# A change to a kernel

A Trainium2 kernel in raw Bass. Each change is traced through the code before it is run; then its result is given, and at the end why.

## The inputs

From the reference program:

~~~python
D_MODEL = 1024
BATCH = 1
SEQ = 128
DEPTH = 1
DEC_BATCH = 1
DEC_SEQ = 1024
PAST_LEN = 128
GRID_W = 64
RWKV_HEADS = 8
RWKV_HEAD_DIM = 64
RWKV_WIDTH = RWKV_HEADS * RWKV_HEAD_DIM
DECAY_LORA = 64
ICLR_LORA = 64
GATE_LORA = 128
N_DIRS = 2
FOURIER_GROUPS = 4
FOURIER_GROUP_DIM = 128
FOURIER_WIDTH = FOURIER_GROUPS * FOURIER_GROUP_DIM
N_BRANCHES = 2
D_FF = 2816
N_MOD = 9
NORM_EPS = 1e-6
GN_EPS = 64e-5
OFF_WD = 3 * RWKV_WIDTH
OFF_AD = OFF_WD + N_DIRS * DECAY_LORA
OFF_GD = OFF_AD + N_DIRS * ICLR_LORA
OFF_F = OFF_GD + GATE_LORA
OFF_GATE = OFF_F + FOURIER_WIDTH
PROJ_W = OFF_GATE + N_BRANCHES * D_MODEL
kernel_name = "hybrid_rwkv7_fnet_macaron_diffusion_step"
_drawn_inputs = setup_inputs
def setup_inputs(seed: int = 0) -> dict:
    key = jax.random.key(seed)
    ks = iter(jax.random.split(key, 40))
    nrm = lambda shape, s: jax.random.normal(next(ks), shape, jnp.float32) * s
    L, D = DEPTH, D_MODEL
    st_shape = (DEC_BATCH, DEPTH, RWKV_HEADS, RWKV_HEAD_DIM, RWKV_HEAD_DIM)
    conv = nrm((L, 3, 3 * RWKV_WIDTH), 0.2)
    conv = conv.at[:, 1].add(1.0)
    return {
        "x_prompt": nrm((BATCH, SEQ, D), 1.0),
        "x_sample": nrm((DEC_BATCH, DEC_SEQ, D), 1.0),
        "state_rwkv_fwd": nrm(st_shape, 0.5),
        "state_rwkv_bwd": nrm(st_shape, 0.5),
        "c": nrm((DEC_BATCH, D), 1.0),
        "c_ctx": nrm((D,), 1.0),
        "ada_w": nrm((L, D, N_MOD * D), 0.5 * D ** -0.5),
        "ada_b": nrm((L, N_MOD * D), 0.01),
        "norm_w": 1.0 + nrm((L, 3, D), 0.02),
        "ffn1_w13": nrm((L, D, 2 * D_FF), D ** -0.5),
        "ffn1_w2": nrm((L, D_FF, D), D_FF ** -0.5),
        "ffn2_w13": nrm((L, D, 2 * D_FF), D ** -0.5),
        "ffn2_w2": nrm((L, D_FF, D), D_FF ** -0.5),
        "w_in": nrm((L, D, PROJ_W), D ** -0.5),
        "gate_b": nrm((L, N_BRANCHES, D), 0.1),
        "conv_rkv": conv,
        "w0": nrm((L, N_DIRS, RWKV_WIDTH), 2.0) - 2.0,
        "w_up": nrm((L, N_DIRS, DECAY_LORA, RWKV_WIDTH), 0.5 * DECAY_LORA ** -0.5),
        "a0": nrm((L, N_DIRS, RWKV_WIDTH), 0.5),
        "a_up": nrm((L, N_DIRS, ICLR_LORA, RWKV_WIDTH), 0.5 * ICLR_LORA ** -0.5),
        "g_up": nrm((L, GATE_LORA, RWKV_WIDTH), GATE_LORA ** -0.5),
        "k_k": 0.85 + nrm((L, RWKV_WIDTH), 0.1),
        "k_a": 1.0 + nrm((L, RWKV_WIDTH), 0.1),
        "r_k": nrm((L, RWKV_HEADS, RWKV_HEAD_DIM), 0.1),
        "lnx_w": 1.0 + nrm((L, RWKV_WIDTH), 0.02),
        "lnx_b": nrm((L, RWKV_WIDTH), 0.02),
        "w_o_rwkv": nrm((L, RWKV_WIDTH, D), RWKV_WIDTH ** -0.5),
        "w_fourier": nrm((L, FOURIER_WIDTH, D), FOURIER_WIDTH ** -0.5),
        "w_out": nrm((L, D, D), D ** -0.5),
        "final_norm": 1.0 + nrm((D,), 0.02),
    }
def setup_inputs(seed=0):
    import zlib
    import numpy as np
    out = dict(_drawn_inputs(seed))
    spreads = {}
    factors = {'state_rwkv_fwd': 8.0,
     'state_rwkv_bwd': 8.0,
     'gate_b': 7.455,
     'lnx_w': 8.0,
     'lnx_b': 8.0,
     'final_norm': 2.932}
    for name, (base, spread) in spreads.items():
        noise = np.random.default_rng([zlib.crc32(name.encode()), seed]).standard_normal(out[name].shape)
        drawn = base * np.exp(spread * noise) if base else spread * noise
        out[name] = __import__('jax').numpy.asarray(drawn.astype(out[name].dtype))
    for name, factor in factors.items():
        out[name] = (out[name] * factor).astype(out[name].dtype)
    return out
~~~

## The kernel

This version passes the check below. Parts that the changes do not touch are left out, as marked.

~~~python
from contextlib import ExitStack, contextmanager
import numpy as np
import concourse.bass as bass
from concourse import mybir
ALU = mybir.AluOpType
ACT = mybir.ActivationFunctionType
F32 = mybir.dt.float32
F32R = mybir.dt.float32r
P = 128
D = 1024
KT = D // P
T_CTX = 128
T_LAT = 1024
T = T_CTX + T_LAT
CH = 384
NC = T // CH
F_TILES = 2816 // P
HEADS, HD = 8, 64
W = HEADS * HD
CT = W // P
CK = 64
FG, FD = 4, 128
LORA = 64
NTT = T // P
# ... lines 25 to 28 left out
J_WD, J_AD, J_GD, J_F, J_GATE = 12, 13, 14, 15, 19
J_END = 35
# ... lines 31 to 42 left out
class Kit:
# ... lines 44 to 50 left out
        self.gate = self.resident("gate", [P, 3, KT, 2])
        self.ones = self.resident("ones", [P, P])
        self.eps = self.resident("eps", [P, 2])
# ... lines 54 to 56 left out
    def sem(self, name):
        s = self.nc.alloc_semaphore(name)
        self.stage_sems.append(s)
        return s
# ... lines 61 to 66 left out
    def col(self, name, i=0, n=1):
        a = PACK[name][0]
        return self.vec[:, a + i:a + i + n]
# ... lines 70 to 98 left out
class Roots:
    SQ = 3
    def __init__(self, kit, ctx, tag, prev, banks, n_inv):
        self.kit, self.nc, self.prev, self.banks, self.n_inv = kit, kit.nc, prev, banks, n_inv
        buf = lambda name, shape: ctx.enter_context(kit.nc.sbuf_tensor(f"{name}_{tag}", shape, F32))
# ... lines 104 to 108 left out
    def at(self, buf, k, c):
        return buf[:, k, c * CH:(c + 1) * CH]
# ... lines 111 to 114 left out
    def square(self, eng, owner, c, i):
# ... lines 116 to 136 left out
    def root(self, act, c):
# ... lines 138 to 140 left out
    def reciprocal(self, dve, c):
        inv = self.inv[:, c % self.n_inv]
        dve.wait_ge(self.rms_ready, c + 1)
        self.nc.vector.reciprocal(inv, inv).then_inc(self.inv_ready, 1)
        dve.wait_ge(self.inv_ready, c + 1)
class Following(Roots):
    opens = False
    def __init__(self, kit, ctx, n, h_hi, h_lo, prev, banks):
        super().__init__(kit, ctx, f"n{n}", prev, banks, 2)
        self.n, self.h_hi, self.h_lo = n, h_hi, h_lo
        buf = lambda name, shape: ctx.enter_context(kit.nc.sbuf_tensor(f"{name}_n{n}", shape, F32))
# ... lines 152 to 154 left out
        self.xn_ready, self.hi_ready = kit.sem(f"xn_ready_n{n}"), kit.sem(f"hi_ready_n{n}")
        self.full_ready = [kit.sem(f"full_ready_{o}_n{n}") for o in ("act", "pool")]
        self.h_ready = [kit.sem(f"h_ready_{o}_n{n}") for o in ("pool", "dve")]
    def wait_ready(self, pe, c):
        for odd in range(2):
            pe.wait_ge(self.h_ready[odd], KT // 2 * (c + 1))
    def affine(self, c, k, cond):
        return (self.kit.scale[:, self.n, k, cond:cond + 1], self.kit.mod[:, 3 * self.n, k, cond:cond + 1])
    def full_free(self, eng, m):
        if m >= DEEP:
            eng.wait_ge(self.h_ready[(m - DEEP) % 2], (m - DEEP) // 2 + 1)
    def scaled(self, dve, m):
# ... lines 167 to 170 left out
        self.nc.vector.tensor_tensor(self.xn[m % DEEP], self.at(self.kit.x, k, c), self.inv[:, c % 2], ALU.mult)\
            .then_inc(self.xn_ready, 1)
    def low(self, eng, m):
# ... lines 174 to 180 stand in the diff
        for d in range(4):
            add(1, d)
# ... lines 183 to 186 left out
        self.reciprocal(dve, 0)
        add(1, 6)
        add(1, 7)
        for m in range(3):
            self.scaled(dve, m)
            add(2, m)
        add(2, 3)
        self.scaled(dve, 3)
        self.low(dve, 1)
        self.scaled(dve, 4)
        self.scaled(dve, 5)
        self.low(dve, 3)
        add(2, 4)
        self.scaled(dve, 6)
        add(2, 5)
        self.low(dve, 5)
        self.scaled(dve, 7)
# ... lines 204 to 218 stand in the diff
        act.wait_ge(self.xn_ready, m + 1)
        for cond, a, b in segments(c):
            scale, shift = self.affine(c, k, cond)
# ... lines 222 to 224 left out
        if m % 2 == 0:
            self.full_free(act, m)
            for cond, a, b in segments(c):
                scale, shift = self.affine(c, k, cond)
# ... lines 229 to 231 left out
    def scalar(self, act, first_high):
# ... lines 233 to 251 left out
        for m in range(KT, NC * KT):
            if m == KT + 3:
                act.wait_ge(self.xn_ready, KT)
                self.root(act, 2)
            self.high(act, m)
    def odd_full(self, pool, m):
        c, k = divmod(m, KT)
        pool.wait_ge(self.xn_ready, m + 1)
        self.full_free(pool, m)
        for cond, a, b in segments(c):
            ins = self.nc.gpsimd.tensor_scalar(self.full[m % DEEP][:, a:b], self.xn[m % DEEP][:, a:b],
                                               *self.affine(c, k, cond), ALU.mult, ALU.add)
        ins.then_inc(self.full_ready[1], 1)
    def pool(self, pool):
        for i in range(4):
            self.square(pool, 1, 0, i)
        for i in range(3):
            self.square(pool, 1, 1, i)
# ... lines 270 to 276 stand in the diff
            if m in (3, 5, 6, 7):
                self.square(pool, 1, 2, (3, 5, 6, 7).index(m))
    def tensor(self, pe):
        self.stats(pe, 2)
class Opening:
# ... lines 282 to 288 left out
    def __init__(self, kit, ctx, scratch, tag):
        nc = kit.nc
        self.nc = nc
        with ExitStack() as before:
            self.first = before.enter_context(nc.sbuf_tensor("ada_first", [P, 2, 4, 2, D], F32))
# ... lines 294 to 298 left out
        self.kit, self.n, self.h_hi, self.h_lo = kit, 0, h_hi, h_lo
        buf = lambda name, shape: scratch.enter_context(nc.sbuf_tensor(f"{name}_n0", shape, F32))
# ... lines 301 to 316 left out
        self.S = {q: kit.sem(q) for q in names}
# ... lines 318 to 320 left out
    def at(self, buf, k, c):
        return buf[:, k, c * CH:(c + 1) * CH]
# ... lines 323 to 335 left out
        kit = self.kit
# ... lines 337 to 412 left out
    def scalar(self, act, split_weights):
        nc, kit, S = self.nc, self.kit, self.S
# ... lines 415 to 421 left out
        def root(c):
# ... lines 423 to 444 left out
        nc, kit, S = self.nc, self.kit, self.S
# ... lines 446 to 479 left out
        S = self.S
# ... lines 481 to 502 left out
        nc, kit = self.nc, self.kit
# ... lines 504 to 509 left out
        kit = self.kit
# ... lines 511 to 524 left out
    def vector(self, dve, split_weights):
        nc, kit, S = self.nc, self.kit, self.S
        def low(m):
            c, k = divmod(m, KT)
            dve.wait_ge(self.hi_ready, m + 1)
            dve.wait_ge(self.full_ready, m + 1)
            nc.vector.tensor_tensor(self.at(self.h_lo, k, c), self.full[m % DEEP],
                                    self.at(self.h_hi, k, c).bitcast(F32), ALU.subtract).then_inc(self.h_ready, 1)
# ... lines 533 to 538 left out
        def normed(m):
            c, k = divmod(m, KT)
            if m >= DEEP:
                dve.wait_ge(self.hi_ready, m - DEEP + 1)
                dve.wait_ge(self.full_ready, m - DEEP + 1)
            nc.vector.tensor_tensor(self.xn[m % DEEP], self.at(kit.x, k, c), self.inv[:, c], ALU.mult)\
                .then_inc(self.xn_ready, 1)
# ... lines 546 to 556 left out
def hidden_stage(kit, tag, tiles, ku, w_up, w_down, norm, moving, combine, gate, prev=None, after=None):
# ... lines 558 to 571 left out
    part = Part()
    part.tiles, part.pairs, part.up_done, part.x_added, part.g_ready, part.w_ready = \
        tiles, pairs, up_done, x_added, g_ready, w_ready
    with ExitStack() as ctx:
        buf = lambda name, shape, dt=F32: ctx.enter_context(nc.sbuf_tensor(f"{name}_{tag}", shape, dt))
# ... lines 577 to 652 left out
        def scalar(act):
            def high(q, f, slot, pair, first):
# ... lines 655 to 661 left out
            def step(i, par, c, early, last):
# ... lines 663 to 697 left out
        def low(dve, q, f, slot):
            dve.wait_ge(w_hi_ready[q], f + 1)
            nc.vector.tensor_tensor(wlo[q][:, slot], raw_of(q, slot), whi[q][:, slot].bitcast(F32),
                                    ALU.subtract).then_inc(w_ready[q], 1)
# ... lines 702 to 706 left out
        def vector(dve):
# ... lines 708 to 715 left out
            def step(i, par, c, early, last):
# ... lines 717 to 878 left out
def ffn(kit, tag, n, w13, w2, prev=None):
# ... lines 880 to 890 left out
        self.ident, self.pair_ones = self.squares[:, 0], self.squares[:, 1]
# ... lines 892 to 896 left out
def projection(kit, mix, x_saved, cst, kd_sum, streams, v_back, g_last, prev):
# ... lines 898 to 908 left out
    S = {q: kit.sem("wo_" + q) for q in names}
# ... lines 910 to 912 left out
    ORDER = [J_WD, J_AD] + list(range(8, 12)) + list(range(4, 8)) + list(range(0, 4)) + list(range(J_GD, J_END))
    CONV_AT, V_AT, WT, W_AT = 2, 2, 6, 10
    FOLD = 8
    part = lambda c: slice(c * CH, (c + 1) * CH)
# ... lines 917 to 919 left out
    window = lambda p: divmod(p - W_AT, WT) if W_AT <= p < W_AT + WT * CT else (None, None)
# ... lines 921 to 923 left out
    with ExitStack() as ctx:
        buf = lambda name, shape, dt=F32: ctx.enter_context(nc.sbuf_tensor(name, shape, dt))
# ... lines 926 to 934 left out
        row = buf("row_out", [P, 2, T + 4])
# ... lines 936 to 942 left out
        def sync(sp):
            sp.wait_ge(prev.up_done, prev.tiles * 3)
            for p in range(2):
                sp.dma_start(raw[:, p], kit.dram["w_in"][ORDER[p]]).then_inc(loaded[p], 16)
# ... lines 947 to 951 left out
            def load_keys(kc):
# ... lines 953 to 955 left out
                sp.dma_start(kk[:, kc % 2], mix[CT + kc]).then_inc(kk_in[kc % 2], 16)
            def store_operands(ct, d):
                for q, out in enumerate(outs(d)):
                    sp.wait_ge(S["out_ready"], outs_before(ct, d) + q + 1)
                    sp.dma_start(by_chunk(streams[d, q, ct]), out).then_inc(stored[d], 16)
# ... lines 961 to 963 left out
            for p in range(J_END):
                j, par = ORDER[p], p % 2
# ... lines 966 to 971 stand in the diff
                    sp.dma_start(mix[j][:, T_CTX:T], row[:, par, T_CTX + 3:T + 3]).then_inc(row_stored[par], 16)
                else:
# ... lines 974 to 978 left out
                    if J_F <= j < J_GATE:
                        sp.wait_ge(S["fold_step"], FOLD * (j - J_F + 1))
                    sp.dma_start(mix[j], row[:, par, 0:T]).then_inc(row_stored[par], 16)
# ... lines 982 to 997 left out
                if w == 0:
# ... lines 999 to 1004 left out
                    sp.dma_start(k_row, mix[CT + ct]).then_inc(S["k_in"], 16)
                    if ct + 1 < CT:
                        load_keys(ct + 1)
                if w == 3:
# ... lines 1009 to 1011 left out
                    else:
# ... lines 1013 to 1023 stand in the diff
        def scalar(act):
            def high(p, first=False):
# ... lines 1026 to 1029 left out
            def first_weights():
                high(0, True)
                high(1, True)
# ... lines 1033 to 1064 left out
            def square(kc):
# ... lines 1066 to 1069 left out
            def root(kc, c):
# ... lines 1071 to 1132 left out
        def low(dve, p):
            dve.wait_ge(w_hi_ready, p + 1)
            nc.vector.tensor_tensor(wlo[:, p % 2], raw[:, p % 2], whi[:, p % 2].bitcast(F32), ALU.subtract)\
                .then_inc(w_ready, 1)
# ... lines 1137 to 1140 left out
        def vector(dve):
# ... lines 1142 to 1168 left out
            def divide(kc, chunks=range(NC)):
                for c in chunks:
                    m, v = kc * NC + c + 1, sq[:, part(c)]
                    dve.wait_ge(S["kk_rooted"], m)
                    nc.vector.tensor_scalar(v, v, 1e-12, None, ALU.max).then_inc(S["kk_guarded"], 1)
                    dve.wait_ge(S["kk_guarded"], m)
                    nc.vector.reciprocal(v, v).then_inc(S["kk_inverted"], 1)
                    dve.wait_ge(S["kk_inverted"], m)
                    nc.vector.tensor_tensor(kk[:, kc % 2, part(c)], kk[:, kc % 2, part(c)], v, ALU.mult)\
                        .then_inc(S["kk_ready"], 1)
# ... lines 1179 to 1207 left out
            def fold(p):
                tt, n = nc.vector.tensor_tensor, FOLD * (ORDER[p] - J_F)
                halves = row[:, p % 2, T_CTX:T].rearrange("p (h r c) -> p h r c", h=2, c=GRID // 2)
                left, right = halves[:, 0], halves[:, 1]
                apart, together = edges[:, 0], edges[:, 1]
                dve.wait_ge(evicted, p * 3 + 3)
                if n:
                    dve.wait_ge(S["fold_step"], n)
                tt(apart, halves[:, :, 1:8, 0], halves[:, :, 15:8:-1, 0], ALU.subtract).then_inc(S["fold_step"], 1)
                tt(together, halves[:, :, 1:8, 0], halves[:, :, 15:8:-1, 0], ALU.add).then_inc(S["fold_step"], 1)
                tt(left[:, 0, 1:32], left[:, 0, 1:32], right[:, 0, 31:0:-1], ALU.subtract).then_inc(S["fold_step"], 1)
                tt(left[:, 1:16, 1:32], left[:, 1:16, 1:32], right[:, 15:0:-1, 31:0:-1], ALU.subtract)\
                    .then_inc(S["fold_step"], 1)
                dve.wait_ge(S["fold_step"], n + 3)
                for half, src in ((left, apart), (right, together)):
                    nc.vector.tensor_copy(half.rearrange("p (k r) c -> p k r c", k=2)[:, :, 1:8, 0], src)\
                        .then_inc(S["fold_step"], 1)
                nc.vector.scalar_tensor_tensor(right[:, 0, 1:32], right[:, 0, 1:32], 2.0, left[:, 0, 31:0:-1], ALU.mult,
                                               ALU.add).then_inc(S["fold_step"], 1)
                dve.wait_ge(S["fold_step"], n + 4)
                nc.vector.scalar_tensor_tensor(right[:, 1:16, 1:32], right[:, 1:16, 1:32], 2.0, left[:, 15:0:-1, 31:0:-1],
                                               ALU.mult, ALU.add).then_inc(S["fold_step"], 1)
# ... lines 1230 to 1239 stand in the diff
                    convolve(p)
                if p == W_AT - 1:
                    divide(0)
                ct, w = window(p)
                if w == 0 and ct + 1 < CT:
                    scale(ct + 1)
                if w == 1:
                    add_up(ct, 1)
# ... lines 1248 to 1256 stand in the diff
                    products(ct, 0)
        def gpsimd(pool):
            norm.pool(pool)
            pool.wait_ge(saved, 16 * KT)
            for ct in range(CT):
# ... lines 1262 to 1264 left out
                r = row[:, (V_AT + ct) % 2]
# ... lines 1266 to 1286 left out
        def tensor(pe):
# ... lines 1288 to 1300 left out
            def sums(kc, c):
# ... lines 1302 to 1354 left out
def scans(kit, cst, streams, v_rows, n_blocks, x_blocks, o, g_last, states_in, states_out, prev):
    nc = kit.nc
    NU = 2 * NTT
    AR, BKV, NKR = 6, 5, 5
    BL = 16
    names = ("masks_in", "preset", "states_in", "states_out", "am_done", "am_ready", "n_out", "n45_ready",
             "n_out_act", "lane_step", "turned_block", "full6", "free6", "full7", "free7", "u_done", "u_act", "u_dve", "z_done",
             "z_ready", "zg_ready", "o_done", "o_ready", "a_done", "a_out", "wa_done", "wa_out", "wy_done")
    S = {q: kit.sem("sc_" + q) for q in names}
    ar_loaded = [kit.sem(f"sc_ar_loaded{p}") for p in range(AR)]
    bkv_loaded = [kit.sem(f"sc_bkv_loaded{p}") for p in range(BKV)]
    x_out = [kit.sem(f"sc_x_out{p}") for p in range(2)]
    n_in = [kit.sem(f"sc_n_in{p}") for p in range(2)]
    x_in = [kit.sem(f"sc_x_in{p}") for p in range(2)]
# ... lines 1369 to 1372 left out
    with ExitStack() as ctx:
        buf = lambda name, shape, dt=F32: ctx.enter_context(nc.sbuf_tensor("sc_" + name, shape, dt))
        nkr = buf("nkr", [P, NKR, 2, CT, 2, 2, CK])
        n45 = buf("n45", [P, 2, 2, HEADS, CK])
        xy16 = buf("xy16", [P, 2, 2, HEADS, CK])
# ... lines 1378 to 1388 left out
        live = lambda k: 0 <= k < NU
# ... lines 1390 to 1392 left out
        slots = range(-4, NU + 1)
# ... lines 1394 to 1400 left out
        diagonal = lambda v: v.rearrange("p (g r) -> p g r", g=2)[:, :, 0:8 * BL].rearrange(
            "p g (s t) -> p g s t", t=BL)[:, :, :, 0:8]
        matrix = lambda v: v[:, 0:BL * BL].rearrange("p (s t) -> p s t", t=BL)
# ... lines 1404 to 1406 left out
        def blocks_of(k, c, b):
# ... lines 1408 to 1413 stand in the diff
        def load_bkv(sp, k):
# ... lines 1415 to 1421 left out
        def load_unit(sp, k):
            if live(k):
                if k >= AR:
                    sp.wait_ge(S["z_done"], 2 * (k - AR) + 2)
                load_ar(sp, k)
                if k >= BKV:
                    sp.wait_ge(S["full7"], f7(k - BKV, "kb1"))
                load_bkv(sp, k)
# ... lines 1430 to 1441 stand in the diff
                    sp.wait_ge(S["turned_block"], k + 1)
                    sp.dma_start(x_blocks[k].rearrange("w p f -> p w f"), lane_x[:, k % 2, :, 0:BL * BL]).then_inc(x_out[k % 2], 16)
                if m >= 0:
                    load_unit(sp, m + 5)
                k = m + 2
                if live(k):
# ... lines 1448 to 1460 stand in the diff
                    sp.dma_start(states_out[d], z[:, 0, d]).then_inc(S["states_out"], 16)
            sp.wait_ge(S["states_out"], 32)
            prev.rows_out(sp)
        def gpsimd(pool):
# ... lines 1465 to 1470 left out
            nc.gpsimd.memset(xy16[:], 0.0).then_inc(S["preset"], 1)
            nc.gpsimd.memset(n45[:], 0.0).then_inc(S["preset"], 1)
# ... lines 1473 to 1481 stand in the diff
                                        g_last[:, m % 2, :, 2 * (m // 2) + c:2 * (m // 2) + c + 1]
                                        .broadcast_to([P, CT, HD]), ALU.mult).then_inc(S["zg_ready"], 1)
            def blocks_out(k):
                pool.wait_ge(S["am_ready"], 4 * k + 4)
                for c in range(1 if k < 2 else 2):
                    for b in range(4):
                        pool.dma_start(*blocks_of(k, c, b)).then_inc(S["n_out"], 16)
            def lanes_in(k):
                pool.wait_ge(S["n_out"], 64 * (k + 1) if k < 2 else 128 * k)
                if k < 2:
                    pool.wait_ge(S["n_out_act"], 64 * (k + 1))
                if k >= 2:
# ... lines 1494 to 1506 stand in the diff
        def scalar(act):
            copy = lambda out, src: nc.scalar.activation(out, src, ACT.Copy)
            def turn_block(k):
                act.wait_ge(S["lane_step"], LANE * (k + 1))
                copy(matrix(lane_x[:, k % 2, 1]).rearrange("p t s -> p s t"), matrix(lane_x[:, k % 2, 0]))\
                    .then_inc(S["turned_block"], 1)
            def from6(n, q, out):
                act.wait_ge(S["full6"], f6(n, q))
                copy(out, bank[6][:]).then_inc(S["free6"], 1)
            def from7(n, q, out):
                act.wait_ge(S["full7"], f7(n, q))
                copy(out, bank[7][:]).then_inc(S["free7"], 1)
            def corrected(m, c):
                act.wait_ge(S["u_done"], 2 * m + c + 1)
                copy(uv[half(c), m % 2, :, 0, c], bank[0][half(c), 0:CT * HD].rearrange("p (c i) -> p c i", c=CT))\
                    .then_inc(S["u_act"], 1)
            def level(k, w):
                act.wait_ge(S["am_ready"], 4 * k + 4)
                if k >= 2:
                    act.wait_ge(S["full6"], f6(k - 2, ("q4", "q5")[w]))
# ... lines 1527 to 1536 left out
            def values(n):
                act.wait_ge(S["full7"], f7(n, "v"))
# ... lines 1539 to 1541 left out
                ins.then_inc(S["free7"], 1)
            def turned_keys(n, c):
                act.wait_ge(S["full7"], f7(n, f"kb{c}"))
                copy(kb[:, n % 2, :, c], bank[7][:].rearrange("p (c i) -> p c i", c=CT)).then_inc(S["free7"], 1)
            for m in slots:
                n = m + 1
                if m + 4 < 2:
                    act.wait_ge(S["am_ready"], 4 * (m + 4) + 4)
                    for b in range(4):
                        act.dma_start(*blocks_of(m + 4, 1, b)).then_inc(S["n_out_act"], 16)
                if live(m - 1) and first_visit(m - 1):
                    outputs(m - 1)
                if m + 2 == 0:
                    act.wait_ge(S["preset"], 7)
                if live(m + 2):
                    turn_block(m + 2)
                if live(m):
                    corrected(m, 0)
                if live(n):
# ... lines 1561 to 1566 stand in the diff
                if live(m):
                    corrected(m, 1)
# ... lines 1569 to 1583 left out
        def vector(dve):
            tt = nc.vector.tensor_tensor
            dve.wait_ge(S["masks_in"], 16)
# ... lines 1587 to 1589 left out
            def plus_one(n, q):
                dve.wait_ge(S["full6"], f6(n, q))
                tt(q_plus[:], eights(bank[6][:]), masks[:, M_EYE].rearrange("p (h t) -> p h t", h=1)
                   .broadcast_to([P, HEADS, CK]), ALU.add).then_inc(S["free6"], 1)
# ... lines 1594 to 1597 left out
            def masked(k, r, e):
                dve.wait_ge(S["am_done"], 2 * k + r + 1)
                tt(nkr[:, k % NKR, e, 2 * r:2 * r + 2].rearrange("p x c m t -> p (x c) (m t)"),
                   bank[4 + e][:].rearrange("p (x f) -> p x f", x=4),
                   masks[:, M_WITHIN].rearrange("p (x f) -> p x f", x=1).broadcast_to([P, 4, 2 * CK]),
                   ALU.mult).then_inc(S["am_ready"], 1)
# ... lines 1604 to 1612 left out
            def row(k, s):
                L, base = 7 - s, LANE * k
                N, X = diagonal(lane_n[:, k % 2]), diagonal(lane_x[:, k % 2, 0])
                if s == 6:
                    if k == 0:
                        dve.wait_ge(S["preset"], 7)
                    dve.wait_ge(n_in[k % 2], 16 * (k // 2 + 1))
                    if k >= 2:
                        dve.wait_ge(x_out[k % 2], 16 * (k // 2))
                    nc.vector.tensor_copy(X[:, :, 6, 7:8], N[:, :, 6, 7:8]).then_inc(S["lane_step"], 1)
                    return
                done = base + 2 * (6 - s) - 1
                p = prod[:, 0:2 * L * L].rearrange("p (g t j) -> p g t j", g=2, t=L)
                dve.wait_ge(S["lane_step"], done)
                tt(p, N[:, :, s:s + 1, s + 1:8].broadcast_to([64, 2, L, L]),
                   X[:, :, s + 1:8, s + 1:8].rearrange("p g j t -> p g t j"), ALU.mult).then_inc(S["lane_step"], 1)
                dve.wait_ge(S["lane_step"], done + 1)
                nc.vector.tensor_reduce(X[:, :, s, s + 1:8], p, mybir.AxisListType.X, ALU.add)\
                    .then_inc(S["lane_step"], 1)
            def corner(k, step):
                done = LANE * k + 13 + step
                N, X = matrix(lane_n[:, k % 2]), matrix(lane_x[:, k % 2, 0])
                p = prod[:].rearrange("p (i t j) -> p i t j", i=8, t=8)
                dve.wait_ge(S["lane_step"], done)
                if step == 0:
                    ins = tt(p, N[:, 0:8, 8:16].rearrange("p i (t j) -> p i t j", t=1).broadcast_to([64, 8, 8, 8]),
                             X[:, 8:16, 8:16].rearrange("p (i j) t -> p i t j", i=1).broadcast_to([64, 8, 8, 8]),
                             ALU.mult)
                elif step == 2:
                    ins = tt(p, X[:, 0:8, 0:8].rearrange("p i (t j) -> p i t j", t=1).broadcast_to([64, 8, 8, 8]),
                             half_way[:].rearrange("p (i j) t -> p i t j", i=1).broadcast_to([64, 8, 8, 8]), ALU.mult)
                else:
# ... lines 1645 to 1651 stand in the diff
                if live(k):
                    masked(k, 0, 0)
                if live(m):
                    corrected(m, 0)
                if live(k):
                    masked(k, 0, 1)
# ... lines 1658 to 1686 left out
        def tensor(pe):
# ... lines 1688 to 1790 left out
            for m in slots:
# ... lines 1792 to 1835 left out
                if live(n):
# ... lines 1837 to 1844 left out
                    pe.wait_ge(S["free6"], f6(n, "x64"))
# ... lines 1846 to 1853 left out
                if live(n):
                    if n:
                        pe.wait_ge(S["u_act"], 2 * n)
                        pe.wait_ge(S["u_dve"], 2 * n)
# ... lines 1858 to 1862 left out
    part = Part()
    part.engines(sync, scalar, vector, gpsimd, tensor)
    return part
def head_norm(kit, cst, mix, o, kd_sum, o_hi, o_lo, waves):
    nc = kit.nc
    s = {q: kit.sem("hn_" + q) for q in (
        "loaded", "mean_done", "centered", "rk_ones", "rk_ready", "squared", "var_done", "rooted", "inverted", "scaled",
# ... lines 1870 to 1881 stand in the diff
        bank = lambda m, q: kit.banks[4 * (m % 2) + q][:, 0:CH]
        waves_bank = lambda u: kit.banks[4 * (u % 2) + 3]
        def skewed(stages):
            for t in range(steps + max(lag for lag, _ in stages)):
                for lag, piece in stages:
                    if 0 <= t - lag < steps:
# ... lines 1888 to 1899 stand in the diff
            sp.dma_start(waves.dft[:], kit.dram["dft_latents"]).then_inc(s["dft_in"], 16)
        def tensor(pe):
            def sums(m):
                if m >= 2:
                    pe.wait_ge(s["rooted"], m - 1)
                nc.tensor.matmul(bank(m, 0), cst.pair_ones, at(o, m), start=True, stop=True).then_inc(s["mean_done"], 1)
            def variance(m):
# ... lines 1907 to 1913 stand in the diff
                nc.tensor.matmul(bank(m, 1), rk_ones[:, ct_of(m)], at(kd_sum, m), start=True, stop=True)\
                    .then_inc(s["bonus_done"], 1)
            def gate(m):
                if m >= 2:
                    pe.wait_ge(s["gated"], m - 1)
                elif m == 0:
                    pe.wait_ge(s["loaded"], 32)
                nc.tensor.matmul(bank(m, 2), g_up[:, ct_of(m) * P:(ct_of(m) + 1) * P], gd[:, part(m)],
                                 start=True, stop=True).then_inc(s["gate_done"], 1)
            def channels(u):
# ... lines 1924 to 1933 left out
                for q in range(FG):
# ... lines 1935 to 1937 left out
                    if u > 2:
                        i, odd = (u - 3) % 4, (u - 3) // 4
                        ins = nc.tensor.matmul(out[:, q * FD:(q + 1) * FD],
# ... lines 1941 to 1947 stand in the diff
                act.wait_ge(s["rk_ready"], m + 1)
                nc.scalar.activation(at(r, m), at(o, m), ACT.Square).then_inc(s["squared"], 1)
            def root(m):
                act.wait_ge(s["var_done"], m + 1)
                nc.scalar.activation(at(r, m), bank(m, 0), ACT.Sqrt, scale=1.0 / HD, bias=kit.eps[:, 1:2])\
                    .then_inc(s["rooted"], 1)
            def affine(m):
                act.wait_ge(s["scaled"], m + 1)
                nc.scalar.activation(at(r, m), at(o, m), ACT.Identity, scale=kit.col("lnx_w", ct_of(m)),
                                     bias=kit.col("lnx_b", ct_of(m))).then_inc(s["affine"], 1)
            def high(m):
                act.wait_ge(s["gated"], m + 1)
                nc.scalar.activation(at(o_hi, m), at(o, m), ACT.Copy).then_inc(s["hi_ready"], 1)
            def channels(u):
# ... lines 1962 to 1969 left out
                elif u == 2:
                    ins = nc.scalar.activation(waves.g_left[0:2, :], src[0:2, :], ACT.Copy)
# ... lines 1972 to 1988 stand in the diff
                nc.vector.tensor_tensor(at(v, m), bank(m, 1), at(v, m), ALU.mult).then_inc(s["bonus_v"], 1)
            def gated(m):
# ... lines 1991 to 2004 stand in the diff
                nc.gpsimd.tensor_tensor(at(v, m), at(v, m), at(r, m), ALU.add).then_inc(s["with_bonus"], 1)
            def low(m):
# ... lines 2007 to 2013 stand in the diff
    return part_of
# ... lines 2015 to 2017 left out
        buf = lambda name, shape: before.enter_context(nc.sbuf_tensor(name, shape, F32))
# ... lines 2019 to 2026 left out
def fourier(kit, waves, f_hi, f_lo, x_saved, prev):
# ... lines 2028 to 2031 left out
    with ExitStack() as ctx:
        buf = lambda name, shape, dt=F32: ctx.enter_context(nc.sbuf_tensor(name, shape, dt))
# ... lines 2034 to 2040 left out
        ORDER = [4, 5, 6, 7, 0, 1, 2, 3]
# ... lines 2042 to 2147 left out
    part = Part()
    part.engines(sync, scalar, vector, gpsimd, tensor)
    part.s, part.before = s, prev.s
# ... lines 2151 to 2154 left out
        self.kit, self.nc, self.mix = kit, kit.nc, mix
# ... lines 2156 to 2187 left out
def final_norm(kit, out, prev):
    nc = kit.nc
    scaled, stored = kit.sem("fn_scaled"), kit.sem("fn_stored")
# ... lines 2191 to 2193 left out
        at = norm.at
# ... lines 2195 to 2235 left out
def program(nc, dram, y_out, states_out):
    scratch = lambda name, shape, dt=F32: nc.dram_tensor(name, shape, dt).ap()
    mix, x_saved = scratch("mix", (J_END, P, T)), scratch("x_saved", (KT, P, T))
    streams, v_back = scratch("streams", (2, 4, CT, P, T)), scratch("v_back", (CT, P, T))
    n_blocks = scratch("n_blocks", (2 * NTT, HEADS, 2, 4, 16, 16))
    x_blocks = scratch("x_blocks", (2 * NTT, 2, 64, 256))
    with ExitStack() as ctx:
        kit = Kit(nc, ctx, dram)
        mixer = ExitStack()
        with ExitStack() as decays:
            with kit.stage():
                first = ffn(kit, "ffn1", 0, "ffn1_w13", "ffn1_w2")
                cst = Constants(kit, mixer)
                o, kd_sum = kit.x[:, 0:CT], kit.x[:, CT:KT]
# ... lines 2250 to 2305 left out
def kernel(x_prompt, x_sample, state_rwkv_fwd, state_rwkv_bwd, c, c_ctx, ada_w, ada_b, norm_w, ffn1_w13, ffn1_w2,
# ... lines 2307 to 2315 left out
    pair_ones = np.kron(np.eye(2, dtype=np.float32), np.ones((HD, HD), np.float32))
# ... lines 2317 to 2347 left out
~~~

## The check

Each version is built for the chip and then run in the instruction-level simulator with its race detector on. The run must end, and the outputs must be finite and agree with the reference within bounds. A version can fail by a data race, a semaphore race, a deadlock, NaN or inf, wrong values, a read of memory that it has not written, or a refusal by the build. The simulator fills memory that was never written with NaN and refuses most reads of bytes that still belong to an earlier tile. The race detector takes semaphore waits and drains, with what follows from them, as order. Queue order serves between TensorE's matmuls and transposes, except in the row-tile case below; on another engine it does not order a compute instruction's write after an earlier compute instruction's read, whatever the distance. It also counts as data races, when nothing orders them, two engines on one PSUM bank and 32-partition quadrant, reads included; two matmuls from different row tiles of one tiling mode into one bank and quadrant; and two Pool instructions in which different Q7 cores both read or both write the same 16 partitions, the cores being counted from each operand's start partition. A wait on an engine's compute instruction covers its earlier compute instructions. Most reads of SBUF or PSUM bytes last written under another tensor's name are refused, padding included.

## Change 1, to the kernel above

~~~diff
--- before.py
+++ after.py
@@ -174,7 +174,7 @@
         c, k = divmod(m, KT)
         eng.wait_ge(self.hi_ready, m + 1)
         eng.wait_ge(self.full_ready[m % 2], m // 2 + 1)
-        engine = self.nc.vector if m % 2 else self.nc.gpsimd
+        engine = self.nc.vector if m % 2 or m >= KT else self.nc.gpsimd
         engine.tensor_tensor(self.at(self.h_lo, k, c), self.full[m % DEEP], self.at(self.h_hi, k, c).bitcast(F32),
                              ALU.subtract).then_inc(self.h_ready[m % 2], 1)
     def beside_vector(self, dve, add):
@@ -204,15 +204,19 @@
         add(2, 6)
         add(2, 7)
     def vector(self, dve):
+        self.reciprocal(dve, 1)
         self.low(dve, 7)
+        dve.wait_ge(self.h_ready[0], KT // 2)
         for m in range(KT, NC * KT):
-            if m % KT == 0:
-                if m > KT:
-                    dve.wait_ge(self.xn_ready, KT)
-                self.reciprocal(dve, m // KT)
+            if m == 2 * KT:
+                self.low(dve, m - 2)
+                self.low(dve, m - 1)
+                dve.wait_ge(self.xn_ready, KT)
+                self.reciprocal(dve, 2)
             self.scaled(dve, m)
-            if (m - 2) % 2 and m - 2 > KT - 1:
+            if KT <= m - 2 < 2 * KT - 2 or m - 2 >= 2 * KT:
                 self.low(dve, m - 2)
+        self.low(dve, NC * KT - 2)
         self.low(dve, NC * KT - 1)
     def high(self, act, m):
         c, k = divmod(m, KT)
@@ -270,7 +274,7 @@
         for m in range(NC * KT):
             if m % 2:
                 self.odd_full(pool, m)
-            else:
+            elif m < KT:
                 self.low(pool, m)
             if m == 1:
                 self.square(pool, 1, 1, 3)
@@ -966,6 +970,11 @@
                 if p + 2 < J_END:
                     sp.wait_ge(w_ready, p + 1)
                     sp.dma_start(raw[:, par], kit.dram["w_in"][ORDER[p + 2]]).then_inc(loaded[par], 16)
+                ct, w = window(p)
+                if w == 4:
+                    store_operands(ct, 1)
+                if w == (4 if ct == CT - 1 else 5):
+                    store_operands(ct, 0)
                 if conv_index(p) is not None:
                     sp.wait_ge(conv_done, conv_index(p) + 1)
                     sp.dma_start(mix[j][:, 0:T_CTX], row[:, par, 1:T_CTX + 1]).then_inc(row_stored[par], 16)
@@ -1013,11 +1022,6 @@
                         rows_stored(11)
                         sp.wait_ge(v_stored[1], 32)
                     sp.dma_start(r_row, mix[ct]).then_inc(S["r_in"], 16)
-                ct, w = window(p)
-                if w == 4:
-                    store_operands(ct, 1)
-                if w == (4 if ct == CT - 1 else 5):
-                    store_operands(ct, 0)
         def rows_out(sp):
             for par in range(2):
                 sp.wait_ge(row_stored[par], rows_before(par, J_END))
@@ -1230,10 +1234,10 @@
             for d in range(2):
                 nc.vector.memset(g_pad[:, d, :, 0:1], 1.0).then_inc(S["pads"], 1)
             for p in range(J_END):
+                if p and J_F <= ORDER[p - 1] < J_GATE:
+                    fold(p - 1)
                 if 2 <= p + 1 < J_END:
                     low(dve, p + 1)
-                if p and J_F <= ORDER[p - 1] < J_GATE:
-                    fold(p - 1)
                 if p == W_AT - 2:
                     scale(0)
                 if conv_index(p) is not None:
@@ -1248,9 +1252,9 @@
                 if w == 2:
                     add_up(ct, 0)
                 if w == 3 and ct + 1 < CT:
-                    divide(ct + 1, (0, 1))
+                    divide(ct + 1, (0,))
                 if w == 4 and ct + 1 < CT:
-                    divide(ct + 1, (2,))
+                    divide(ct + 1, (1, 2))
                 if w == 4:
                     products(ct, 1)
                 if w == (4 if ct == CT - 1 else 5):
@@ -1408,6 +1412,10 @@
             at = 64 * c + BL * b
             return (n_blocks[k, :, c, b].rearrange("h s t -> s h t"),
                     nkr[at:at + BL, k % NKR, :, :, c, 0, BL * b:BL * b + BL].rearrange("s e x t -> s (e x) t"))
+        def inverses_of(k, c, b):
+            at = 64 * c + BL * b
+            return (xy16[at:at + BL, k % 2, :, :, BL * b:BL * b + BL].rearrange("s w h t -> s (w h) t"),
+                    x_blocks[k].rearrange("w (h c b) (s t) -> c b s (w h) t", c=2, b=4, t=BL)[c, b])
         def load_ar(sp, k):
             for q in range(2):
                 sp.dma_start(*ar_of(k, q)).then_inc(ar_loaded[k % AR], 16)
@@ -1430,12 +1438,15 @@
         def first_loads(sp):
             load_unit(sp, 0)
             sp.dma_start(masks[:], kit.dram["masks"]).then_inc(S["masks_in"], 16)
+            load_unit(sp, 1)
+            load_unit(sp, 2)
             for d in range(2):
                 sp.dma_start(z[:, 1, d], states_in[d]).then_inc(S["states_in"], 16)
         prev.follow_loads = first_loads
         def sync(sp):
-            for k in range(1, 5):
-                load_unit(sp, k)
+            sp.wait_ge(n_in[0], 16)
+            load_unit(sp, 3)
+            load_unit(sp, 4)
             for m in slots:
                 k = m + 2
                 if live(k):
@@ -1448,13 +1459,9 @@
                     sp.wait_ge(x_out[k % 2], 16 * (k // 2 + 1))
                     if k >= 2:
                         sp.wait_ge(S["full7"], f7(k - 2, "y32"))
-                    for c in range(2):
+                    for c in range(2 if k else 1):
                         for b in range(4):
-                            at = 64 * c + BL * b
-                            sp.dma_start(xy16[at:at + BL, k % 2, :, :, BL * b:BL * b + BL]
-                                         .rearrange("s w h t -> s (w h) t"),
-                                         x_blocks[k].rearrange("w (h c b) (s t) -> c b s (w h) t", c=2, b=4, t=BL)[c, b]
-                                         ).then_inc(x_in[k % 2], 16)
+                            sp.dma_start(*inverses_of(k, c, b)).then_inc(x_in[k % 2], 16)
                 if m in (1, 2):
                     d = m - 1
                     sp.wait_ge(S["z_ready"], 2 * d + 2)
@@ -1473,9 +1480,9 @@
             pool.wait_ge(S["preset"], 5)
             for p in range(2):
                 nc.gpsimd.memset(lane_x[:, p, 0, 0:BL * (BL + 1):BL + 1], 1.0).then_inc(S["preset"], 1)
-            pool.wait_ge(S["masks_in"], 16)
-            pool.wait_ge(S["states_in"], 32)
             def grown(m, c):
+                if m == 0 and c == 0:
+                    pool.wait_ge(S["states_in"], 32)
                 if m or c:
                     pool.wait_ge(S["z_ready"], 2 * m + (1 if c else -1))
                 nc.gpsimd.tensor_tensor(zg[:, c], z_of(m),
@@ -1494,13 +1501,12 @@
                     pool.wait_ge(S["lane_step"], LANE * (k - 1))
                 pool.dma_start(lane_n[:, k % 2, 0:BL * BL], n_blocks[k].rearrange("h c b s t -> (h c b) (s t)"))\
                     .then_inc(n_in[k % 2], 16)
-            grown(0, 0)
             for m in slots:
                 if live(m):
                     grown(m, 1)
                 if live(m + 4):
                     blocks_out(m + 4)
-                if 0 < m + 1 < NU:
+                if live(m + 1):
                     grown(m + 1, 0)
                 if live(m + 4):
                     lanes_in(m + 4)
@@ -1561,6 +1567,10 @@
                     from7(n, "y", y[:].rearrange("p h t -> p (h t)"))
                 if live(m + 2):
                     level(m + 2, 0)
+                if m + 2 == 0:
+                    act.wait_ge(x_out[0], 16)
+                    for b in range(4):
+                        act.dma_start(*inverses_of(0, 1, b)).then_inc(x_in[0], 16)
                 if live(n):
                     from6(n, "x32", x_wide[:].rearrange("p h t -> p (h t)"))
                     from7(n, "y32", y_wide[:].rearrange("p h t -> p (h t)"))
@@ -1645,7 +1655,17 @@
                     ins = nc.vector.tensor_reduce(half_way[:] if step == 1 else X[:, 0:8, 8:16], p,
                                                   mybir.AxisListType.X, ALU.add)
                 ins.then_inc(S["lane_step"], 1)
-            for m in slots:
+            def lanes(l):
+                for s in range(6, -1, -1):
+                    row(l, s)
+                for step in range(4):
+                    corner(l, step)
+            for k in range(3):
+                for r, e in ((0, 0), (0, 1), (1, 0), (1, 1)):
+                    masked(k, r, e)
+            lanes(0)
+            lanes(1)
+            for m in slots[3:]:
                 n, l, k = m + 1, m + 3, m + 4
                 if live(m - 1) and not first_visit(m - 1):
                     outputs(m - 1)
@@ -1870,12 +1890,14 @@
         "affine", "bonus_done", "bonus_v", "with_bonus", "gate_done", "gated", "hi_ready", "lo_ready",
         "f_in", "dft_in", "g_done", "g_ready")}
     r_loaded, v_loaded = ([kit.sem(f"hn_{q}_loaded{ct}") for ct in range(CT)] for q in "rv")
+    r_first = [kit.sem(f"hn_r_first{c}") for c in range(NC)]
     with ExitStack() as ctx:
         buf = lambda name, shape, dt=F32: ctx.enter_context(nc.sbuf_tensor(name, shape, dt))
         r, v = buf("hn_r", [P, CT, T]), buf("hn_v", [P, CT, T])
         gd, g_up = buf("hn_gd", [P, T]), buf("hn_g_up", [P, W])
         rk_ones = buf("hn_rk_ones", [P, CT, P])
         f, cs = buf("fo_f", [P, FG, T]), buf("fo_cs", [P, 2 * FD])
+        one_root = buf("hn_one_root", [P, 1])
         steps = CT * NC
         ct_of, part = (lambda m: m // NC), (lambda m: slice(m % NC * CH, m % NC * CH + CH))
         at = lambda a, m: a[:, ct_of(m), part(m)]
@@ -1888,12 +1910,16 @@
                         piece(t - lag)
         def sync(sp):
             for ct in range(CT):
-                sp.dma_start(r[:, ct], mix[ct]).then_inc(r_loaded[ct], 16)
+                if ct == 0:
+                    for c in range(NC):
+                        sp.dma_start(r[:, 0, part(c)], mix[0][:, part(c)]).then_inc(r_first[c], 16)
+                else:
+                    sp.dma_start(r[:, ct], mix[ct]).then_inc(r_loaded[ct], 16)
+                sp.dma_start(v[:, ct], mix[2 * CT + ct]).then_inc(v_loaded[ct], 16)
                 if ct == 0:
                     sp.dma_start(g_up[:], kit.dram["g_up"]).then_inc(s["loaded"], 16)
                     sp.dma_start(gd[:], mix[J_GD]).then_inc(s["loaded"], 16)
-                sp.dma_start(v[:, ct], mix[2 * CT + ct]).then_inc(v_loaded[ct], 16)
-                if ct == 0:
+                if ct == 1:
                     sp.dma_start(cs[:], kit.dram["dft_features"]).then_inc(s["f_in"], 16)
                     sp.dma_start(f[:], mix[J_F:J_GATE].rearrange("c p t -> p c t")).then_inc(s["f_in"], 16)
             sp.dma_start(waves.dft_ctx[:], kit.dram["dft_context"]).then_inc(s["dft_in"], 16)
@@ -1907,7 +1933,7 @@
                 pe.wait_ge(s["squared"], m + 1)
                 nc.tensor.matmul(bank(m, 0), cst.pair_ones, at(r, m), start=True, stop=True).then_inc(s["var_done"], 1)
             def bonus(m):
-                pe.wait_ge(s["rk_ones"], CT)
+                pe.wait_ge(s["rk_ones"], ct_of(m) + 1)
                 pe.wait_ge(s["rk_ready"], m + 1)
                 if m >= 2:
                     pe.wait_ge(s["bonus_v"], m - 1)
@@ -1941,7 +1967,7 @@
                                                f[:, q, T_CTX + 512 * (1 - odd):][:, i * P:(i + 1) * P],
                                                cs[:, odd * FD:(odd + 1) * FD], start=True, stop=True)
                 ins.then_inc(s["g_done"], 1)
-            skewed([(0, sums), (1, bonus), (1, variance), (2, gate), (2, channels)])
+            skewed([(0, sums), (1, bonus), (1, variance), (2, gate), (3, channels)])
         def scalar(act):
             def square(m):
                 act.wait_ge(s["centered"], m + 1)
@@ -1972,17 +1998,16 @@
                 else:
                     ins = nc.scalar.activation(waves.g[:, u - 3], src[:], ACT.Copy)
                 ins.then_inc(s["g_ready"], 1)
-            skewed([(0, square), (1, root), (2, channels), (2, affine), (3, high)])
+            nc.scalar.activation(one_root[:], kit.eps[:, 0:1], ACT.Sqrt)
+            skewed([(0, square), (1, root), (2, affine), (3, channels), (3, high)])
         def vector(dve):
             def center(m):
                 dve.wait_ge(s["mean_done"], m + 1)
                 nc.vector.scalar_tensor_tensor(at(o, m), bank(m, 0), -1.0 / HD, at(o, m), ALU.mult, ALU.add)\
                     .then_inc(s["centered"], 1)
-            def normed(m):
+            def inverse(m):
                 dve.wait_ge(s["rooted"], m + 1)
                 nc.vector.reciprocal(at(kd_sum, m), at(r, m)).then_inc(s["inverted"], 1)
-                dve.wait_ge(s["inverted"], m + 1)
-                nc.vector.tensor_tensor(at(o, m), at(o, m), at(kd_sum, m), ALU.mult).then_inc(s["scaled"], 1)
             def bonus(m):
                 dve.wait_ge(s["bonus_done"], m + 1)
                 dve.wait_ge(v_loaded[ct_of(m)], 16)
@@ -1991,14 +2016,17 @@
                 dve.wait_ge(s["with_bonus"], m + 1)
                 dve.wait_ge(s["gate_done"], m + 1)
                 nc.vector.tensor_tensor(at(o, m), bank(m, 2), at(v, m), ALU.mult).then_inc(s["gated"], 1)
-            skewed([(0, center), (2, bonus), (3, gated), (1, normed)])
+            skewed([(0, center), (2, bonus), (3, gated), (1, inverse)])
         def gpsimd(pool):
-            for ct in range(CT):
-                nc.gpsimd.tensor_scalar(rk_ones[:, ct], cst.pair_ones, kit.col("r_k", ct), None, ALU.mult)\
-                    .then_inc(s["rk_ones"], 1)
             def weighted(m):
-                pool.wait_ge(r_loaded[ct_of(m)], 16)
+                pool.wait_ge(r_loaded[ct_of(m)] if ct_of(m) else r_first[m], 16)
                 nc.gpsimd.tensor_tensor(at(kd_sum, m), at(r, m), at(kd_sum, m), ALU.mult).then_inc(s["rk_ready"], 1)
+                if m % NC == 0:
+                    nc.gpsimd.tensor_scalar(rk_ones[:, ct_of(m)], cst.pair_ones, kit.col("r_k", ct_of(m)), None, ALU.mult)\
+                        .then_inc(s["rk_ones"], 1)
+            def normed(m):
+                pool.wait_ge(s["inverted"], m + 1)
+                nc.gpsimd.tensor_tensor(at(o, m), at(o, m), at(kd_sum, m), ALU.mult).then_inc(s["scaled"], 1)
             def with_bonus(m):
                 pool.wait_ge(s["affine"], m + 1)
                 pool.wait_ge(s["bonus_v"], m + 1)
@@ -2007,7 +2035,7 @@
                 pool.wait_ge(s["hi_ready"], m + 1)
                 nc.gpsimd.tensor_tensor(at(o_lo, m), at(o, m), at(o_hi, m).bitcast(F32), ALU.subtract)\
                     .then_inc(s["lo_ready"], 1)
-            skewed([(0, weighted), (2, with_bonus), (3, low)])
+            skewed([(0, weighted), (2, with_bonus), (3, low), (1, normed)])
     part_of = Part()
     part_of.engines(sync, scalar, vector, gpsimd, tensor)
     part_of.s, part_of.steps = s, steps
~~~

### Trace

1. Hunks in order.
- `Following.low`: even m >= KT moves from Pool to DVE; `h_ready[0]`.
- `Following.vector`: `reciprocal(1)` first, a new `h_ready[0]` wait, all later lows on DVE.
- `Following.pool`: lows only for m < KT.
- projection `sync`: `store_operands` moves ahead of the row stores.
- projection `vector`: `fold` before `low`; `divide` chunks regrouped.
- scans: `inverses_of`; units 1 and 2 load earlier; wait on `n_in[0]`; half of unit 0's `xy16` loads move to ACT; `x_out[0]`, `x_in[0]`.
- scans Pool: `masks_in` wait dropped, `states_in` wait moved into `grown`.
- scans DVE: prologue in place of `slots[0:3]`.
- head_norm: `r_first`, `one_root`, load order, `rk_ones` per ct, `normed` to Pool, `channels` lag 3.

2. `Following.vector`. `h_ready[0]` takes Pool's increments for m = 0, 2, 4, 6, then DVE's for m = 8 to 22. Can DVE's m = 8 fill Pool's count? `dve.wait_ge(self.h_ready[0], KT // 2)` waits for 4 before it. The DVE lows are 8 to 13 in the loop (`m - 2 < 14`), 14 and 15 at m = 16, 16 to 21, then 22 and 23. Each appears once, each parity in rising order, giving 12 per parity, which equals `KT // 2 * 3`. `low(15)` at m = 16 needs `hi_ready` 16 and `full_ready[1]` 8; these need `xn_ready` 16, from `scaled(15)` earlier on DVE. `reciprocal(1)` formerly followed `low(7)` at m = 8; `root(act, 1)` is in lines left out. `reciprocal(2)` keeps its `xn_ready` wait. `DEEP` and the waits of `scaled` are left out; `full_free` waits only on lows of m - DEEP.

3. Pool side. Dropping the even lows removes Pool's waits on `hi_ready` and `full_ready[0]`. `odd_full` writes `full[m % DEEP]` behind its own `full_free`, and reads `xn` behind `xn_ready`, so its accesses keep their cover.

4. projection `sync`. `ct, w = window(p)` is now set before the later `if w == 0` and `if w == 3` blocks. Formerly those saw either the previous trip's value or one set in lines 982 to 997, which are left out; the binding cannot be settled. `store_operands` waits on `out_ready` from `products` at the same p on DVE. On DVE `convolve(p)` precedes `products`; whether it needs a row store now queued behind the operand stores concerns only row p - 2, stored on an earlier trip. `conv_done` for p is then already met.

5. projection `vector`. `fold(p - 1)` waits `evicted >= 3p`. PE tile p - 1 needs `w_ready` p, given by `low(p - 1)` on trip p - 2, so `low(p + 1)` is not needed first. `divide` keeps m = kc*3 + c + 1 rising across (0,) then (1, 2); counts are the same.

6. scans loads. Units 1 and 2 have k < BKV = 5, so `load_unit` has no waits; `ar`/`bkv` allocation against `prev.follow_loads` is left out, unit 0 uses the same hook with slot 0. `sp.wait_ge(n_in[0], 16)` needs `lanes_in(0)`, from `blocks_out(0)`, from `am_ready` 4, from `am_done` 2 of unit 0. The DVE prologue also needs units 1 and 2 before `lanes(0)`; both are loaded before the wait. Can `n_in[0]` step past 16 unordered? The next increment is `lanes_in(2)`, behind `lane_step >= LANE`, which follows DVE's own wait on `n_in[0]` 16. Unit 3 is needed at `masked(3)`, slot -1, after SP's wait clears. No cycle.

7. ACT's loads into `xy16`. At m = -2 ACT waits `preset` 7, which covers the `xy16` memset, then `x_out[0]` 16, which covers the store of `x_blocks[0]`. SP issues 4 DMAs (c = 0), ACT 4 (c = 1): 8 × 16 = 128 on `x_in[0]`, the same total. The halves write partitions 0 to 63 and 64 to 127. SP's store needs `turned_block` 1, from `turn_block(0)` earlier in the same ACT trip. `level(0, 0)` stands between and needs `am_ready` 4 only. The next `x_in[0]` increments, unit 2, follow `f7(0, "y32")`. The PE wait on `x_in` is left out. Plain DMAs from ACT are legal by the Trainium skill, "DMA: Bandwidth & Descriptors".

8. scans Pool. `grown(0, 0)` now runs at m = -1, before `grown(0, 1)` at m = 0, with the `states_in` 32 wait inside; `zg_ready` order is kept. No printed Pool instruction reads `masks`; lines 1465 to 1470 are left out and preceded the dropped wait anyway.

9. scans DVE prologue. Slots -4, -3, -2 held `masked` for k = 0, 1, 2 and lanes l = 0, 1; m, m - 1 and n are not live there. The prologue issues exactly those, giving `am_ready` 12 and `lane_step` 2 × 17. Does `masked(2)` depend on `lanes(0)`? PE's slot order is left out; printed waits show banks 4 and 5 released by `am_ready` only, and `nkr` slots 0 to 2 are fresh. Work for unit m + 2 = 0 on DVE in lines 1658 to 1686 cannot be checked. `row(1, 6)` waits `n_in[1]`, from Pool at m = -3, which needs `n_out_act` 128 issued by ACT at m = -3, before its `turn_block(0)`.

10. head_norm loads. `weighted` for m = 0, 1, 2 waits `r_first[m]`, one DMA each; m = 3 to 11 wait `r_loaded[ct]`. `r_loaded[0]` is unused. `bonus(m)` waits `rk_ones >= ct + 1`, raised after `weighted(3 ct)`, in ct order. `loaded` 32 and `f_in` 32 are unchanged in total.

11. `inverse` writes `kd_sum(m)`, last read by PE `bonus(m)`. `rooted` m + 1 follows `var_done` m + 1, and `variance(m)` follows `bonus(m)` on PE, so that wait covers it. Pool `normed(m)` reads `o(m)` from `center(m)`; `inverted` m + 1 comes from a later DVE instruction. It overwrites `o(m)` after ACT `square(m)`, covered through `squared`, `var_done`, `rooted`. All operands are SBUF at partition 0, legal on Pool. `low(m)` and `with_bonus(m)` touch other chunks than `normed` beside them.

12. Cycle test, by trip t. Pool: `with_bonus(t-2)` needs `affine(t-2)`, which needs `normed(t-2)` from trip t - 1. `low(t-3)` needs ACT `high(t-3)`, after `gated(t-3)`, after `with_bonus(t-3)` from trip t - 1. ACT's `root(t-1)` precedes them and needs `variance(t-1)`, behind PE `sums(t)` (`rooted` t - 1), `bonus(t-1)` (`bonus_v` t - 2, DVE trip t - 1) and `gate(t-3)` (`gated` t - 4). DVE `center(t-1)` needs `sums(t-1)`. All point backwards. `channels` shifts by one on both PE and ACT, in bank q = 3 alone.

13. `one_root`. The Sqrt reads `kit.eps[:, 0:1]`, resident, and writes a [128, 1] tile nobody reads, with no increment. Its neighbour `square(0)` shares no bytes. The order against earlier users of those bytes rests on the stage boundary in `Kit`, left out; against later users, later ACT increments cover it.

14. Weighing. No printed line gives a certain fault. The possible ones, in order: an unseen order around steps 4, 6, 9 and 13 (race), then a cycle in the scans prologue. The riskiest new access is ACT's load into `xy16`, closed by `act.wait_ge(S["preset"], 7)` and `act.wait_ge(x_out[0], 16)`. The forecast is a pass.

Verdict before the run: it passes the check (chance of passing: 70 in 100).

### Result

The version failed with a semaphore race.

~~~text
SemaphoreRace: Pool (I-5647) waits for semaphore $214 sc_n_out_act >= 64, which can be met by Activation (I-1777) (incremented it to 16), Activation (I-1778) (incremented it to 32), Activation (I-1779) (incremented it to 48), Activation (I-1780) (incremented it to 64) and also by Activation (I-1778) (incremented it to 32), Activation (I-1779) (incremented it to 48), Activation (I-1780) (incremented it to 64), Activation (I-1782) (incremented it to 80): on hardware the wait may pass after either.
~~~

## Trying a fix

Pool's `lanes_in(0)` waits for `n_out_act` 64, the sum of ACT's four unit 0 block stores, I-1777 to I-1780. I-1782, the first unit 1 store, can stand in for a missing 16. ACT issues it after `am_ready` 8 only. Before the change, DVE issued `masked(1)` among the rows of lane unit 0, likely with `row(0, 6)` ahead of its last part; that row waits `n_in[0]` 16, behind Pool's wait. The new prologue runs `masked(0)` to `masked(2)` before `lanes(0)`, so `am_ready` 8 no longer implies Pool's wait. A repair that keeps the shared semaphore and Pool's wait for 64 must order unit 1's stores after unit 0's increments or after Pool's wait. A wait on ACT for its own 64 does so and keeps the prologue. `n_out` lacks the slip: Pool itself waits before `blocks_out(k + 1)`. `n_in` and `x_out` reuse is ordered through `lane_step`.

~~~diff
--- before.py
+++ after.py
@@ -1554,4 +1554,6 @@
                 if m + 4 < 2:
                     act.wait_ge(S["am_ready"], 4 * (m + 4) + 4)
+                    if m + 4 == 1:
+                        act.wait_ge(S["n_out_act"], 64)
                     for b in range(4):
                         act.dma_start(*blocks_of(m + 4, 1, b)).then_inc(S["n_out_act"], 16)
~~~

ACT's own wait at m = -3 can count only unit 0's four stores, since unit 1's are issued behind it. I-1782 then follows all increments that Pool's 64 counts, and Pool's 128 needs all eight. The stores finish without help from ACT, so no cycle arises and no total changes. The remaining risk is a hidden fault elsewhere in this large change, such as PE's unseen slot order or the new `xy16` loads. Chance of passing: 77 in 100.

The patched version passed the check.

The run confirms that ACT's wait for 64 orders unit 1's stores after the four increments that Pool's first wait counts. This cures the fault; the patched version was not run on a chip. The prologue stays. What is given up is the overlap of the two groups of stores: at m = -3 ACT's whole queue, its later `turn_block(0)` included, waits for unit 0's stores to land. Waiting on ACT for `n_in[0]` 16 would also order them. The old place of `masked(1)` was, as marked, a guess at left-out lines.

## Why change 1 failed

The rule comes from the message. The Trainium skill, "DMA: Bandwidth & Descriptors", agrees: DMA completion is not FIFO per issuing engine, and a later DMA's increments can fill an earlier one's count on a shared semaphore. A chip could therefore load stale `n_blocks[0]` into `lane_n` (not run). ACT's lines also stand in the passing kernel, where DVE's order likely protected them.

The trace in hindsight. Step 9 went wrong. It found that "The prologue issues exactly those", compared counts and looked for a cycle, but did not ask which order was lost by putting all `masked` calls ahead of `lanes(0)`. It met the semaphore only as "`n_out_act` 128 issued by ACT at m = -3", the full total, and never visited the partial wait for 64 at k = 0.

Step 6 traced `lanes_in(0)` only "from `blocks_out(0)`", omitting its `n_out_act` wait. It tested overshoot for `n_in[0]` alone.

Step 9's "printed waits show banks 4 and 5 released by `am_ready` only" is unsupported, since no such PE wait is printed. Its counts of 12 and 2 × 17 hold.

Step 14's "No printed line gives a certain fault" was false: the printed lines of ACT, DVE and Pool show this one. The other places that step 14 suspected stand unchanged in the patched version, and the check did not object to them.

To carry over. When a change hoists work ahead of a wait on one engine, list every semaphore downstream that is waited for at less than its final total. For each, check that the increments which the wait does not count are still ordered after that wait, or after the increments that it counts.
